# A change to a kernel

A Trainium2 kernel in Tile for eight cores. Each change is traced through the code before it is run; then its result is given, and at the end why.

## The inputs

From the reference program:

~~~python
D_MODEL = 2048
BATCH = 1
SEQ = 256
DEPTH = 1
D_MIX = D_MODEL
CONV_W = D_MIX // 2
CONV_GROUPS = 16
GLA_HEADS = 4
GLA_DV = D_MIX - CONV_W
HEAD_V = GLA_DV // GLA_HEADS
GLA_DK = GLA_DV // 2
HEAD_K = GLA_DK // GLA_HEADS
GATE_RANK = 16
GATE_TAU = 16
CHUNK = 64
CONV_K = 3
D_FF = 5632
EPS = 1e-6
D_IN = 3 * CONV_W + 2 * GLA_DK + 2 * GLA_DV + GATE_RANK
kernel_name = "hybrid_conv_gla_convffn_adaln"
_drawn_inputs = setup_float32
def setup_float32(seed: int = 0) -> dict:
    key = jax.random.key(0)
    ks = jax.random.split(key, 20)
    n = jax.random.normal
    f = jnp.float32
    L = DEPTH
    return {
        "x": n(ks[0], (BATCH, SEQ, D_MODEL), f),
        "c": n(ks[1], (BATCH, D_MODEL), f),
        "w_mod": n(ks[2], (L, D_MODEL, 6 * D_MODEL), f) * (0.5 * D_MODEL ** -0.5),
        "b_mod": 0.01 * n(ks[3], (L, 6 * D_MODEL), f),
        "mix_pre_w": 1.0 + 0.05 * n(ks[4], (L, D_MODEL), f),
        "mix_post_w": 1.0 + 0.05 * n(ks[5], (L, D_MODEL), f),
        "w_in": n(ks[6], (L, D_MODEL, D_IN), f) * D_MODEL ** -0.5,
        "conv_w": n(ks[7], (L, CONV_K, CONV_W), f) * CONV_K ** -0.5,
        "gate_w2": n(ks[8], (L, GATE_RANK, GLA_DK), f) * GATE_RANK ** -0.5,
        "gate_b": 0.01 * n(ks[9], (L, GLA_DK), f),
        "gla_norm_w": 1.0 + 0.05 * n(ks[10], (L, HEAD_V), f),
        "w_out": n(ks[11], (L, D_MIX, D_MODEL), f) * D_MIX ** -0.5,
        "ffn_pre_w": 1.0 + 0.05 * n(ks[12], (L, D_MODEL), f),
        "ffn_post_w": 1.0 + 0.05 * n(ks[13], (L, D_MODEL), f),
        "w_up": n(ks[14], (L, D_MODEL, 2 * D_FF), f) * D_MODEL ** -0.5,
        "ffn_conv_w": n(ks[15], (L, CONV_K, 2 * D_FF), f) * CONV_K ** -0.5,
        "w_down": n(ks[16], (L, D_FF, D_MODEL), f) * D_FF ** -0.5,
    }
def setup_float32(seed=0):
    import zlib
    import numpy as np
    out = dict(_drawn_inputs(seed))
    spreads = {}
    factors = {'b_mod': 3.431,
     'mix_post_w': 3.486,
     'gate_b': 8.0,
     'gla_norm_w': 7.809,
     'ffn_pre_w': 2.985,
     'ffn_post_w': 3.92}
    for name, (base, spread) in spreads.items():
        noise = np.random.default_rng([zlib.crc32(name.encode()), seed]).standard_normal(out[name].shape)
        drawn = base * np.exp(spread * noise) if base else spread * noise
        out[name] = __import__('jax').numpy.asarray(drawn.astype(out[name].dtype))
    for name, factor in factors.items():
        out[name] = (out[name] * factor).astype(out[name].dtype)
    return out
def setup_inputs():
    return {k: jnp.asarray(v).astype(jnp.bfloat16) for k, v in setup_float32(0).items()}
~~~

## The kernel

This version passes the check below.

~~~python
import numpy as np
import ml_dtypes
import concourse.bass as bass
import concourse.tile as tile
from concourse import mybir
BF = mybir.dt.bfloat16
F32 = mybir.dt.float32
ALU = mybir.AluOpType
ACTF = mybir.ActivationFunctionType
EPS = 1e-6
D = 2048
DFF = 5632
GROUPS = [list(range(8))]
QK_SCALE = 128.0 ** -0.5
def input_shard_spec():
    return {
        "w_out": (None, ("core_a", "core_b", "hbm"), None),
        "w_down": (None, ("core_a", "core_b", "hbm"), None),
    }
def _level_masks():
    j = np.arange(128)[:, None]
    i = np.arange(128)[None, :]
    m = np.zeros((128, 8, 128), np.float32)
    for l in range(7):
        b = 1 << l
        m[:, l + 1, :] = (i // (2 * b) == j // (2 * b)) & ((i // b) % 2 == 1) & ((j // b) % 2 == 0)
    m[:, 0, :] = i == j
    return (m * QK_SCALE).astype(ml_dtypes.bfloat16)
def kernel(tc, ins, outs):
    nc = tc.nc
    out = outs[0]
    V, S, P, G = nc.vector, nc.scalar, nc.tensor, nc.gpsimd
    ET = mybir.EngineType
    ident_d = nc.inline_tensor(np.eye(128, dtype=ml_dtypes.bfloat16), "ident")
    masks_d = nc.inline_tensor(_level_masks(), "lvmasks")
    sel = np.zeros((128, 240), np.float32)
    sel[np.arange(128), 112 + np.arange(128) % 16] = 1.0
    sel_d = nc.inline_tensor(sel.astype(ml_dtypes.bfloat16), "selsum")
    blk = (np.arange(128)[:, None] % 16 == np.arange(128)[None, :] % 16).astype(np.float32)
    blk_d = nc.inline_tensor(blk, "blkones")
    flag = np.zeros((8, 128, 1), np.int32)
    flag[4:] = 1
    flag_d = nc.inline_tensor(flag, "glaflag")
    from contextlib import ExitStack
    with ExitStack() as es:
        wp = es.enter_context(tc.tile_pool(name="wp", bufs=1))
        t8 = es.enter_context(tc.tile_pool(name="t8", bufs=3))
        cp = es.enter_context(tc.tile_pool(name="cp", bufs=1))
        mp = es.enter_context(tc.tile_pool(name="mp", bufs=2))
        rp = es.enter_context(tc.tile_pool(name="rp", bufs=1))
        ps = es.enter_context(tc.tile_pool(name="ps", bufs=4, space=bass.MemoryType.PSUM))
        mA_rx = rp.tile([128, 8, 4], F32, name="mA_rx")
        mB_rx = rp.tile([128, 8, 2], F32, name="mB_rx")
        mS_rx = rp.tile([128, 8, 4], F32, name="mS_rx")
        mC_rx = rp.tile([128, 8, 2], F32, name="mC_rx")
        y_rx = [rp.tile([128, 8, 256], BF, name=f"y_rx{i}") for i in range(2)]
        h_rx = rp.tile([128, 16, 256], BF, name="h_rx")
        f_rx = [t[:].rearrange("p a b -> p (a b)") for t in y_rx]
        hh_rx = [h_rx[:, 8 * i:8 * i + 8, :] for i in range(2)]
        shared = [mA_rx[:], mB_rx[:], mS_rx[:], mC_rx[:], h_rx[:]] + [t[:] for t in y_rx]
        cc = es.enter_context(tc.collective(replica_groups=GROUPS, shared_outs=shared, sems=16))
        sems = iter(cc.sems)
        es.enter_context(tc.manual_schedule(engines={ET.PE, ET.Activation, ET.SP, ET.DVE, ET.Pool}))
        def send(dst, src, **kw):
            sm = next(sems)
            inc = cc.remote_dma_broadcast_einops(dst, src, remote_sem=sm, **kw)
            cc.wait_inc(sm, inc, acquire=[dst])
        def allgather(dst, src):
            send(dst, src, repeat="R p f -> S p R f")
        chain = []
        DEPTH = 3
        SYNC = mybir.DependencyInfo(mybir.DependencyClass.Sync, mybir.DependencyReason.DATA)
        todo = []
        held = []
        def load(dst, src):
            todo.append((dst, src))
        def hold(inst):
            held.append(inst)
        def issue(n=1000):
            for dst, src in todo[:n]:
                i = nc.sync.dma_start(out=dst, in_=src)
                if len(chain) >= DEPTH:
                    tc.add_manual_dep(i.ins, chain[-DEPTH].ins.name, SYNC, reason="pace")
                while held:
                    tc.add_manual_dep(i.ins, held.pop().ins.name, SYNC, reason="send first")
                chain.append(i)
            del todo[:n]
        def small(dst, src):
            return nc.sync.dma_start(out=dst, in_=src)
        epsc = cp.tile([128, 1], F32, name="epsc")
        G.memset(epsc[:], EPS)
        def rsqrt(dst, src, scale=1.0):
            S.activation(dst, src, ACTF.Ln, bias=epsc[0:dst.shape[0], :], scale=scale)
            S.activation(dst, dst, ACTF.Exp, scale=-0.5)
        def bank(tag="b", bufs=None):
            return ps.tile([128, 512], F32, tag=tag, name=tag, **({"bufs": bufs} if bufs else {}))
        def joint():
            S.preload_act_table_set("natural_log_exp_and_others")
        def silu_set():
            S.preload_act_table(ACTF.Silu)
        ident = cp.tile([128, 128], BF, name="ident")
        identf = cp.tile([128, 128], F32, name="identf")
        masks = cp.tile([128, 8, 128], BF, name="masks")
        selt = cp.tile([128, 240], BF, name="selt")
        blkt = cp.tile([128, 128], F32, name="blkt")
        isgla = cp.tile([128, 1], mybir.dt.int32, name="isgla")
        crow = cp.tile([128, 16], BF, name="crow")
        cact = cp.tile([128, 16], BF, name="cact")
        browA = cp.tile([1, 512], BF, name="browA")
        browB = cp.tile([1, 4, 256], BF, name="browB")
        one1 = cp.tile([1, 1], BF, name="one1")
        onesD = cp.tile([128, 128], BF, name="onesD")
        onesH = cp.tile([128, 128], BF, name="onesH")
        vr1 = cp.tile([16, 128], BF, name="vr1")
        vrows = cp.tile([96, 128], BF, name="vrows")
        vecs = cp.tile([128, 96], F32, name="vecs")
        prew = cp.tile([128, 16], F32, name="prew")
        gw = cp.tile([32, 128], BF, name="gw")
        xown = cp.tile([32, 2048], BF, name="xown")
        alr = cp.tile([32, 256], BF, name="alr")
        act = cp.tile([128, 6, 256], BF, name="act")
        wA = wp.tile([128, 16, 512], BF, tag="mAC", name="wA")
        wB = wp.tile([128, 16, 768], BF, tag="mBwd", name="wB")
        win = wp.tile([128, 12544], BF, tag="winwg", name="win")
        wa = win[:, 0:256].rearrange("p (k f) -> p k f", f=16)
        wq = win[:, 256:2304].rearrange("p (k f) -> p k f", f=128)
        wk = win[:, 2304:4352].rearrange("p (k f) -> p k f", f=128)
        w1 = win[:, 4352:8448].rearrange("p (k f) -> p k f", f=256)
        w2 = win[:, 8448:12544].rearrange("p (k f) -> p k f", f=256)
        wout = wp.tile([128, 2, 2048], BF, name="wout")
        x_sb = t8.tile([128, 2, 2048], BF, tag="t8", name="x_sb")
        silu_set()
        xv = ins["x"][0].rearrange("(h p) d -> p h d", p=128)
        load(x_sb[:, 0, :], xv[:, 0, :])
        load(x_sb[:, 1, :], xv[:, 1, :])
        issue()
        S.dma_start(out=crow[:], in_=ins["c"][0].rearrange("(p k) -> p k", k=16))
        S.dma_start(out=ident[:], in_=ident_d[:, :])
        pid = nc.sync.partition_id()
        r4 = nc.sync.snap(pid % 4)
        isg = nc.sync.snap(pid // 4)
        offa = nc.sync.snap(r4 * (256 - 128 * isg) + isg * 3072)
        offb = nc.sync.snap(r4 * (256 - 128 * isg) + isg * (3584 - 128) + 128)
        off1 = nc.sync.snap(r4 * 256 + isg * 3072 + 1024)
        off2 = nc.sync.snap(r4 * 256 + isg * 3072 + 2048)
        mod = ins["w_mod"][0].rearrange("(p k) n -> p k n", k=16)
        bmod = ins["b_mod"]
        small(browA[:], bmod[:, bass.ds(pid * 512, 512)])
        for i in range(4):
            load(wA[:, 4 * i:4 * i + 4, :], mod[:, 4 * i:4 * i + 4, bass.ds(pid * 512, 512)])
        wi = ins["w_in"][0].rearrange("(k p) n -> p k n", p=128)
        load(wa, wi[:, :, 6144:6160])
        for w_, o_, n_ in ((wq, offa, 128), (wk, offb, 128), (w1, off1, 256), (w2, off2, 256)):
            for i in range(2):
                load(w_[:, 8 * i:8 * i + 8, :], wi[:, 8 * i:8 * i + 8, bass.ds(o_, n_)])
        for i in range(2):
            load(wout[:, i, :], ins["w_out"][0][i * 128:(i + 1) * 128, :])
        for slot, q in ((0, 0), (1, 2), (2, 1)):
            for i in range(2):
                load(wB[:, 8 * i:8 * i + 8, slot * 256:(slot + 1) * 256],
                     mod[:, 8 * i:8 * i + 8, bass.ds(pid * 256 + 4096 + 2048 * q, 256)])
        G.memset(one1[:], 1.0)
        G.memset(onesD[:], 1.0 / 2048)
        G.memset(onesH[:], 1.0 / 256)
        G.memset(alr[:], 1.0)
        G.memset(vrows[:], 0.0)
        G.memset(act[0:64, 5, :], 0.0)
        rows = lambda nm: ins[nm][0].rearrange("(t p) -> t p", p=128)
        fcw = ins["ffn_conv_w"][0]
        S.dma_start(out=vr1[:], in_=rows("mix_pre_w"))
        issue(5)
        small(gw[0:16, :], ins["gate_w2"][0][:, bass.ds(r4 * 128, 128)])
        small(gw[16:17, :], ins["gate_b"][:, bass.ds(r4 * 128, 128)])
        issue(1)
        def smalls():
            issue(3)
            small(masks[:], masks_d[:, :, :])
            small(vrows[48:50, :], rows("gla_norm_w"))
            small(vrows[50:56, :], ins["conv_w"][0][:, bass.ds(r4 * 256, 256)].rearrange("k (t p) -> k t p", p=128))
            issue(1)
            small(vrows[0:16, :], rows("mix_post_w"))
            small(vrows[16:32, :], rows("ffn_pre_w"))
            small(vrows[32:48, :], rows("ffn_post_w"))
            issue(1)
            for g in range(2):
                small(vrows[56 + 15 * g:71 + 15 * g, :],
                      fcw[:, bass.ds(pid * 704 + g * DFF, 640)].rearrange("k (t p) -> k t p", p=128))
                small(vrows[86:89, 64 * g:64 * g + 64], fcw[:, bass.ds(pid * 704 + g * DFF + 640, 64)])
            issue(1)
            small(isgla[:], flag_d[bass.ds(pid, 1), :, :].rearrange("o p f -> (o p) f"))
            small(browB[:, 0:3, :],
                  bmod[:, 4096:4096 + 6144].rearrange("o (q f) -> o q f", q=3)[:, :, bass.ds(pid * 256, 256)])
            issue(5)
            for h in range(2):
                small(xown[16 * h:16 * h + 16, :], ins["x"][0][bass.ds(pid * 16 + 128 * h, 16), :])
            issue(2)
        xn = t8.tile([128, 2, 2048], BF, tag="t8", name="xn")
        sq = t8.tile([128, 2, 2048], BF, tag="t8", name="sq")
        ssx = cp.tile([128, 2], F32, name="ssx")
        rsx = cp.tile([128, 2], F32, name="rsx")
        ssp = cp.tile([128, 2, 2], F32, name="ssp")
        XC = 1152
        for h in range(2):
            S.activation(sq[:, h, 0:XC], x_sb[:, h, 0:XC], ACTF.Square, accum_out=ssp[:, h, 0:1])
            V.scalar_tensor_tensor(sq[:, h, XC:], x_sb[:, h, XC:], 1.0, x_sb[:, h, XC:], ALU.mult, ALU.mult,
                                   accum_out=ssp[:, h, 1:2])
            V.tensor_tensor(ssx[:, h:h + 1], ssp[:, h, 0:1], ssp[:, h, 1:2], ALU.add)
            if h == 0:
                S.activation(cact[:], crow[:], ACTF.Silu)
                joint()
                rsqrt(rsx[:, 0:1], ssx[:, 0:1], 1.0 / D)
                V.tensor_scalar(xn[:, 0, :], x_sb[:, 0, :], rsx[:, 0:1], None, ALU.mult)
        rsqrt(rsx[:, 1:2], ssx[:, 1:2], 1.0 / D)
        V.tensor_scalar(xn[:, 1, :], x_sb[:, 1, :], rsx[:, 1:2], None, ALU.mult)
        xnT = t8.tile([128, 16, 256], BF, tag="t8", name="xnT")
        def mod_cols(w, c0, brow, ncol, krange, acc):
            for k in krange:
                if k == 0:
                    for j in range(ncol):
                        P.matmul(acc[:, j:j + 1], brow(j), one1[:], start=(j == 0), stop=False, skip_group_check=True)
                for j in range(ncol):
                    P.matmul(acc[:, j:j + 1], w[:, k, c0 + j * 128:c0 + (j + 1) * 128], cact[:, k:k + 1],
                             start=False, stop=(k == 15), skip_group_check=True)
        def mod_res(acc, ncol, nm):
            res = cp.tile([128, ncol], F32, name=nm)
            i = V.tensor_copy(res[:], acc[:, 0:ncol])
            return res, i
        accA = bank()
        bA = lambda j: browA[0:1, j * 128:(j + 1) * 128]
        for h in range(2):
            for q in range(4):
                b = ps.tile([128, 4, 128], BF, tag="tr", name="tr", bufs=2)
                for t in range(4):
                    dt_ = 4 * q + t
                    P.transpose(b[:, t, :], xn[:, h, dt_ * 128:(dt_ + 1) * 128], ident[:])
                dst = xnT[:, 4 * q:4 * q + 4, h * 128:(h + 1) * 128]
                if q % 2 == 0:
                    V.tensor_copy(dst, b[:])
                else:
                    S.copy(dst, b[:])
            if h == 0:
                mod_cols(wA, 0, bA, 4, range(0, 4), accA)
        bv1 = ps.tile([128, 16], BF, tag="tr", name="trv1", bufs=2)
        P.transpose(bv1[:, 0:16], vr1[:], ident[0:16, 0:16])
        V.tensor_copy(prew[:], bv1[:, 0:16])
        mod_cols(wA, 0, bA, 4, range(4, 16), accA)
        mA, mA_copy = mod_res(accA, 4, "mA")
        allgather(mA_rx[:], mA[:])
        hold(mA_copy)
        smalls()
        def late_vectors():
            bv = ps.tile([128, 96], BF, tag="tr", name="trv", bufs=2)
            P.transpose(bv[:, 0:96], vrows[:], ident[0:96, 0:96])
            V.tensor_copy(vecs[:], bv[:, 0:96])
        xT = cp.tile([128, 2, 2, 8, 16], F32, name="xT")
        def own_x():
            V.tensor_copy(identf[:], ident[:])
            bx = bank()
            for j in range(2):
                for c in range(8):
                    t, pos = 2 * c + j, 8 * j + c
                    P.matmul(bx[:, pos * 32:(pos + 1) * 32], xown[:, t * 128:(t + 1) * 128], ident[0:32, 0:32],
                             start=True, stop=True)
            S.copy(xT[:].rearrange("p h a b c -> p (a b) h c"), bx[:].rearrange("p (q h c) -> p q h c", h=2, c=16))
        def dummy(n, w=256):
            bd = ps.tile([128, 512], F32, tag="s", name="dummy", bufs=2)
            for _ in range(n):
                P.matmul(bd[:, 0:w], onesD[:], hdum[:, 0:w], start=True, stop=True)
        preA = cp.tile([128, 16], F32, name="preA")
        V.scalar_tensor_tensor(preA[:], mA_rx[:, 4:8, :].rearrange("p a b -> p (a b)"), 1.0, prew[:],
                               ALU.add, ALU.mult)
        shm = mA_rx[:, 0:4, :].rearrange("p a b -> p (a b)")
        hT = t8.tile([128, 16, 256], BF, tag="t8", name="hT")
        for t in range(16):
            if t % 3 == 2:
                S.activation(hT[:, t, :], xnT[:, t, :], ACTF.Identity, bias=shm[:, t:t + 1], scale=preA[:, t:t + 1])
            else:
                V.tensor_scalar(hT[:, t, :], xnT[:, t, :], preA[:, t:t + 1], shm[:, t:t + 1], ALU.mult, ALU.add)
        def proj(dst, w, c0, m):
            for k in range(16):
                P.matmul(dst, w[:, k, c0:c0 + m], hT[:, k, :], start=(k == 0), stop=(k == 15))
                yield
        def run(g, n=1000):
            for _ in range(n):
                if next(g, 0) == 0:
                    return
        def seq(*gs):
            for g in gs:
                for _ in g:
                    yield 1
        ba = bank()
        run(seq(proj(ba[0:16, 0:256], wa, 0, 16)))
        V.tensor_copy(alr[0:16, :], ba[0:16, 0:256])
        bq = bank()
        run(seq(proj(bq[:, 0:256], wq, 0, 128)))
        bg = bank()
        P.matmul(bg[:, 0:256], gw[0:17, :], alr[0:17, :], start=True, stop=True)
        run(seq(proj(bq[:, 256:512], wk, 0, 128)))
        z = t8.tile([128, 256], F32, tag="m2", name="z", bufs=6)
        zn = t8.tile([128, 256], F32, tag="m2", name="zn", bufs=6)
        ga = cp.tile([128, 256], F32, name="ga")
        S.copy(z[:], bg[:, 0:256])
        V.scalar_tensor_tensor(zn[:], z[:], -1.0, z[:], ALU.mult, ALU.min)
        S.activation(zn[:], zn[:], ACTF.Exp)
        S.activation(zn[:], zn[:], ACTF.Ln, bias=1.0)
        V.scalar_tensor_tensor(ga[:], z[:], 0.0, zn[:], ALU.min, ALU.subtract)
        S.activation(ga[:], ga[:], ACTF.Exp, scale=1.0 / 16)
        qk = cp.tile([128, 2, 256], BF, name="qk")
        S.copy(qk[:, 0, :], bq[:, 0:256])
        S.copy(qk[:, 1, :], bq[:, 256:512])
        silu_set()
        b1 = bank()
        b2 = bank()
        drip = seq(proj(b1[:, 0:256], w1, 0, 128), proj(b1[:, 256:512], w1, 128, 128))
        drip2 = seq(proj(b2[:, 0:256], w2, 0, 128), proj(b2[:, 256:512], w2, 128, 128))
        S_sb = cp.tile([128, 8, 2, 128], BF, name="S_sb")
        qp = cp.tile([128, 256], BF, name="qp")
        kq = cp.tile([128, 256], BF, name="kq")
        vc = cp.tile([128, 2, 256], BF, name="vc")
        vt = cp.tile([128, 2, 256], BF, name="vt")
        Ts = [ga]
        V.tensor_tensor(qp[:], qk[:, 0, :], ga[:], ALU.mult)
        G.tensor_copy(kq[:], qk[:, 1, :])
        lev = [ps.tile([128, 2, 2, 128], F32, tag="s", name=f"lev{i}", bufs=2) for i in range(4)]
        def smm(l, lhs, rhs):
            for h in range(2):
                P.matmul(lev[l // 2][:, l % 2, h, :], lhs[:, h * 128:(h + 1) * 128],
                         rhs[:, h * 128:(h + 1) * 128], start=True, stop=True)
        def step(n):
            run(drip, n)
        step(8)
        smm(0, qk[:, 1, :], qk[:, 0, :])
        for l in range(7):
            if l == 4:
                run(drip)
                S.copy(vc[:, 0, :], b1[:, 0:256])
                S.copy(vc[:, 1, :], b1[:, 256:512])
            if l < 4:
                run(drip, 6)
            else:
                run(drip2, 6)
            if l == 6:
                bt = ps.tile([128, 2, 256], BF, tag="tr", name="trvt", bufs=2)
                for h in range(2):
                    for t in range(2):
                        P.transpose(bt[:, h, t * 128:(t + 1) * 128], vc[:, t, h * 128:(h + 1) * 128], ident[:])
                S.copy(vt[:], bt[:])
            smm(l + 1, kq, qp)
            B = 1 << l
            nb = 256 // (2 * B)
            qv = qp[:].rearrange("p (n t b) -> p n t b", t=2, b=B)
            kv = kq[:].rearrange("p (n t b) -> p n t b", t=2, b=B)
            tv = Ts[l][:].rearrange("p (n t) -> p n t", t=2)
            V.tensor_tensor(qv[:, :, 1, :], qv[:, :, 1, :], tv[:, :, 0].unsqueeze(2).to_broadcast([128, nb, B]), ALU.mult)
            G.tensor_tensor(kv[:, :, 0, :], kv[:, :, 0, :], tv[:, :, 1].unsqueeze(2).to_broadcast([128, nb, B]), ALU.mult)
            if l < 6:
                T2 = cp.tile([128, nb], F32, name=f"T{l}")
                V.tensor_tensor(T2[:], tv[:, :, 0], tv[:, :, 1], ALU.mult)
                Ts.append(T2)
            if l % 2 == 0:
                i = l // 2
                V.tensor_tensor(S_sb[:, 2 * i:2 * i + 2, :, :], lev[i][:],
                                masks[:, 2 * i:2 * i + 2, :].unsqueeze(2).to_broadcast([128, 2, 2, 128]), ALU.mult)
        run(drip2)
        late_vectors()
        sr = cp.tile([128, 2, 256], BF, name="sr")
        S.activation(sr[:].rearrange("p a b -> p (a b)"), b2[:], ACTF.Silu)
        joint()
        u = t8.tile([128, 2, 256], F32, tag="m2", name="u", bufs=6)
        cv = t8.tile([128, 2, 256], F32, tag="m2", name="cv", bufs=6)
        V.tensor_tensor(u[:].rearrange("p a b -> p (a b)"), vc[:].rearrange("p a b -> p (a b)"), b2[:], ALU.mult)
        for t in range(2):
            S.activation(cv[:, t, :], u[:, t, :], ACTF.Copy, scale=vecs[:, 54 + t:55 + t])
        b128 = bank()
        P.matmul(b128[:, 0:128], kq[:, 0:128], qp[:, 128:256], start=True, stop=True)
        S128 = cp.tile([128, 128], BF, name="S128")
        V.tensor_scalar(S128[:], b128[:, 0:128], QK_SCALE, None, ALU.mult)
        bo = bank()
        osq = cp.tile([128, 512], BF, name="osq")
        bss = bank()
        for h in range(2):
            for d in range(2):
                o_ = bo[:, h * 256 + d * 128: h * 256 + (d + 1) * 128]
                for l in range(8):
                    P.matmul(o_, vt[:, h, d * 128:(d + 1) * 128], S_sb[:, l, h, :], start=(l == 0),
                             stop=(l == 7 and h == 0))
                if h == 1:
                    P.matmul(o_, vt[:, 0, d * 128:(d + 1) * 128], S128[:], start=False, stop=True)
            S.activation(osq[:, h * 256:(h + 1) * 256], bo[:, h * 256:(h + 1) * 256], ACTF.Square)
        for h in range(2):
            for d in range(2):
                P.matmul(bss[:, h * 128:(h + 1) * 128], onesH[:], osq[:, h * 256 + d * 128:h * 256 + (d + 1) * 128],
                         start=(d == 0), stop=(d == 1))
        rso = cp.tile([128, 256], F32, name="rso")
        og = cp.tile([128, 2, 256], BF, name="og")
        yg = cp.tile([128, 2, 256], BF, name="yg")
        y = cp.tile([128, 2, 256], BF, name="y")
        ysend = [t8.tile([128, 8, 16, 16], BF, tag="ys", name=f"ys{i}", bufs=2) for i in range(2)]
        def half(h):
            return slice(h * 128, h * 128 + 128)
        def conv_mix(h):
            lo, hs = h * 128, half(h)
            for t in range(2):
                for sft, kk in ((1, 1), (2, 0)):
                    a = max(lo, sft)
                    V.scalar_tensor_tensor(cv[:, t, a:lo + 128], u[:, t, a - sft:lo + 128 - sft],
                                           vecs[:, 50 + 2 * kk + t:51 + 2 * kk + t], cv[:, t, a:lo + 128],
                                           ALU.mult, ALU.add)
            V.tensor_tensor(y[:, :, hs], qk[:, :, hs], cv[:, :, hs], ALU.mult)
            for d in range(2):
                V.scalar_tensor_tensor(og[:, d, hs], bo[:, h * 256 + d * 128:h * 256 + (d + 1) * 128],
                                       vecs[:, 48 + d:49 + d], sr[:, d, hs], ALU.mult, ALU.mult)
        def gla_mix(h):
            hs = half(h)
            V.tensor_tensor(yg[:, :, hs], og[:, :, hs], rso[:, hs].unsqueeze(1).to_broadcast([128, 2, 128]), ALU.mult)
            V.copy_predicated(y[:, :, hs], isgla[:].unsqueeze(2).to_broadcast([128, 2, 128]), yg[:, :, hs])
        def w_out(h):
            for q in range(4):
                b = bank("s", 2) if q % 2 else bank()
                for a in range(4):
                    pos = 4 * q + a
                    dt_ = 2 * (pos % 8) + pos // 8
                    for f in range(2):
                        P.matmul(b[:, a * 128:(a + 1) * 128], wout[:, f, dt_ * 128:(dt_ + 1) * 128], y[:, f, half(h)],
                                 start=(f == 0), stop=(f == 1))
                dst = ysend[h][:, :, 4 * q:4 * q + 4, :].rearrange("p r a t -> p a r t")
                src = b[:].rearrange("p (a r t) -> p a r t", a=4, t=16)
                if q % 2 == 1 or h == 0:
                    i = S.copy(dst, src)
                else:
                    V.tensor_copy(dst, src)
            if h == 0:
                hold(i)
            send(y_rx[h][:], ysend[h][:].rearrange("p r a b -> p r (a b)"), rearrange="R p S f -> S p R f")
        conv_mix(0)
        for h in range(2):
            rsqrt(rso[:, half(h)], bss[:, half(h)])
        gla_mix(0)
        conv_mix(1)
        gla_mix(1)
        w_out(0)
        issue(2)
        accB = bank()
        mod_cols(wB, 0, lambda j: browB[0:1, 0, j * 128:(j + 1) * 128], 2, range(16), accB)
        mB, _ = mod_res(accB, 2, "mB")
        allgather(mB_rx[:], mB[:])
        w_out(1)
        accS = bank("s", 2)
        mod_cols(wB, 256, lambda j: browB[0:1, 2 - j // 2, (j % 2) * 128:(j % 2 + 1) * 128], 4, range(16), accS)
        mS, _ = mod_res(accS, 4, "mS")
        allgather(mS_rx[:], mS[:])
        own_x()
        wdn = wp.tile([128, 6, 2048], BF, tag="mBwd", name="wdn")
        wug = wp.tile([128, 16, 704], BF, tag="winwg", name="wug")
        wuv = wp.tile([128, 16, 704], BF, name="wuv")
        wC = wp.tile([128, 16, 256], BF, tag="mAC", name="wC")
        wu = ins["w_up"][0].rearrange("(k p) n -> p k n", p=128)
        for c0, c1 in ((0, 256), (256, 512), (512, 704)):
            for k in range(0, 16, 8):
                load(wuv[:, k:k + 8, c0:c1], wu[:, k:k + 8, bass.ds(pid * 704 + DFF + c0, c1 - c0)])
                load(wug[:, k:k + 8, c0:c1], wu[:, k:k + 8, bass.ds(pid * 704 + c0, c1 - c0)])
        for i in range(2):
            load(wC[:, 8 * i:8 * i + 8, :], mod[:, 8 * i:8 * i + 8, bass.ds(pid * 256 + 10240, 256)])
        wd = ins["w_down"][0]
        V.memset(wdn[0:64, 5, :], 0.0)
        for f in range(5):
            load(wdn[:, f, :], wd[f * 128:(f + 1) * 128, :])
        load(wdn[64:128, 5, :], wd[640:704, :])
        issue()
        small(selt[:], sel_d[:, :])
        small(blkt[:], blk_d[:, :])
        small(browB[:, 3, :], bmod[:, bass.ds(pid * 256 + 10240, 256)])
        v3 = lambda ap: ap.rearrange("p (a b) -> p a b", b=16)
        bc_d = lambda t_: t_[:].rearrange("p a b -> p (a b)").unsqueeze(2).to_broadcast([128, 16, 16])
        bc_t = lambda ap: ap.unsqueeze(1).to_broadcast([128, 16, 16])
        jc = lambda ap: ap.rearrange("p c j -> p j c")
        vjc = lambda c0: vecs[:, c0:c0 + 16].rearrange("p (c j) -> p j c", j=2)
        gm = cp.tile([128, 2, 8], F32, name="gm")
        f2A = cp.tile([128, 2, 8], F32, name="f2A")
        shf = cp.tile([128, 2, 8], F32, name="shf")
        x1 = [cp.tile([128, 16, 16], F32, name=f"x1{h}") for h in range(2)]
        x1t = [cp.tile([128, 256], F32, name=f"x1t{h}") for h in range(2)]
        def stats(src, tag):
            s2 = cp.tile([128, 16, 16], BF, name=f"s2{tag}")
            S.activation(s2[:], src, ACTF.Square)
            bs = bank()
            for t in range(16):
                P.matmul(bs[:, 0:16], onesD[:], s2[:, t, :], start=(t == 0), stop=(t == 15))
            rs = cp.tile([128, 16], F32, name=f"rs{tag}")
            rsqrt(rs[:], bs[:, 0:16])
            return rs
        bsum = [None, None]
        ry = [None, None]
        for h in range(2):
            bsum[h] = bank()
            for s in range(8):
                P.matmul(bsum[h][:, 0:256], ident[:], y_rx[h][:, s, :], start=(s == 0), stop=(s == 7))
            ry[h] = stats(v3(bsum[h][:, 0:256]), f"y{h}")
            if h == 0:
                V.tensor_tensor(gm[:], jc(mB_rx[:]), vjc(0), ALU.mult)
                V.scalar_tensor_tensor(f2A[:], jc(mS_rx[:, :, 0:2]), 1.0, vjc(16), ALU.add, ALU.mult)
                V.tensor_copy(shf[:], jc(mS_rx[:, :, 2:4]))
            X = x1[h][:]
            V.tensor_tensor(X, v3(bsum[h][:, 0:256]), bc_d(gm), ALU.mult)
            V.tensor_tensor(X, X, bc_t(ry[h][:]), ALU.mult)
            V.tensor_tensor(X, X, xT[:, h, :, :, :].rearrange("p a b c -> p (a b) c"), ALU.add)
            r2 = stats(X, f"x{h}")
            h2 = t8.tile([128, 16, 16], F32, tag="m2", name="h2", bufs=6)
            h2b = cp.tile([128, 16, 16], BF, name=f"h2b{h}")
            V.tensor_tensor(h2[:], X, bc_d(f2A), ALU.mult)
            V.tensor_tensor(h2[:], h2[:], bc_t(r2[:]), ALU.mult)
            V.tensor_tensor(h2b[:], h2[:], bc_d(shf), ALU.add)
            allgather(hh_rx[h], h2b[:].rearrange("p a b -> p (a b)"))
        silu_set()
        bt1 = bank()
        for h in range(2):
            for j in range(2):
                P.matmul(bt1[:, h * 256 + j * 128:h * 256 + (j + 1) * 128],
                         x1[h][:, j * 8:(j + 1) * 8, :].rearrange("p c t -> p (c t)"), identf[:], start=True, stop=True)
            S.copy(x1t[h][:], bt1[:, h * 256:(h + 1) * 256])
        kpos = lambda k: (k % 2) * 8 + k // 2
        def hk(k, h=None):
            p_ = kpos(k)
            r_ = slice(0, 16) if h is None else slice(8 * h, 8 * h + 8)
            return h_rx[:, r_, p_ * 16:(p_ + 1) * 16]
        def conv_tile(b, vcol, step_, nm):
            wv = [vecs[:, vcol + step_ * i:vcol + step_ * i + 1] for i in range(3)]
            a_ = mp.tile([128, 256], F32, name=nm)
            S.activation(a_[:], b, ACTF.Copy, scale=wv[2])
            V.scalar_tensor_tensor(a_[:, 1:], b[:, 0:255], wv[1], a_[:, 1:], ALU.mult, ALU.add)
            V.scalar_tensor_tensor(a_[:, 2:], b[:, 0:254], wv[0], a_[:, 2:], ALU.mult, ALU.add)
            return a_
        def gate(t, b):
            ag = conv_tile(b[:, 0:256], 56 + t, 5, "ag")
            av = conv_tile(b[:, 256:512], 71 + t, 5, "av")
            sg = mp.tile([128, 256], F32, name="sg")
            S.activation(sg[:], ag[:], ACTF.Silu)
            V.tensor_tensor(act[:, t, :], sg[:], av[:], ALU.mult)
        bp = [bank(), bank()]
        for h in range(2):
            for k in range(16):
                for t in range(2):
                    for half, w in ((0, wug), (1, wuv)):
                        o_ = half * 256 + h * 128
                        P.matmul(bp[t][:, o_:o_ + 128], w[:, k, t * 128:(t + 1) * 128], hk(k, h),
                                 start=(k == 0 and half == 0 and h == 0), stop=(k == 15), skip_group_check=True)
        gate(0, bp[0])
        gate(1, bp[1])
        b = bank()
        for k in range(16):
            P.matmul(b[0:64, 0:256], wug[:, k, 640:704], hk(k), start=(k == 0), stop=(k == 15), skip_group_check=True)
            P.matmul(b[64:128, 0:256], wuv[:, k, 640:704], hk(k), start=(k == 0), stop=(k == 15), skip_group_check=True)
        at = conv_tile(b[:, 0:256], 86, 1, "ag")
        sg = mp.tile([128, 256], F32, name="sg")
        S.activation(sg[64:128, :], at[0:64, :], ACTF.Silu)
        V.tensor_tensor(act[64:128, 5, :], sg[64:128, :], at[64:128, :], ALU.mult)
        for t in range(2, 5):
            b = bank()
            for half, w in ((0, wug), (1, wuv)):
                for k in range(16):
                    P.matmul(b[:, half * 256:(half + 1) * 256], w[:, k, t * 128:(t + 1) * 128], hk(k),
                             start=(k == 0), stop=(k == 15))
            gate(t, b)
        joint()
        accC = bank()
        mod_cols(wC, 0, lambda j: browB[0:1, 3, j * 128:(j + 1) * 128], 2, range(16), accC)
        mC, _ = mod_res(accC, 2, "mC")
        allgather(mC_rx[:], mC[:])
        fsend = [t8.tile([128, 2048], BF, tag="ys", name=f"fs{c}", bufs=2) for c in range(2)]
        gfB = cp.tile([128, 256], F32, name="gfB")
        def down(h, c):
            b = bank()
            for f in range(6):
                P.matmul(b[:], act[:, f, h * 128:(h + 1) * 128], wdn[:, f, c * 512:(c + 1) * 512],
                         start=(f == 0), stop=(f == 5))
            if c % 2 == 0:
                V.tensor_copy(fsend[h][:, c * 512:(c + 1) * 512], b[:])
            else:
                S.copy(fsend[h][:, c * 512:(c + 1) * 512], b[:])
        def fx(h, c0, c1):
            send(f_rx[h][:, c0 * 512:c1 * 512], fsend[h][:, c0 * 512:c1 * 512], rearrange="R (S t) f -> S (R t) f")
        def gfprep():
            gfp = cp.tile([128, 2, 8], F32, name="gfp")
            V.tensor_tensor(gfp[:], jc(mC_rx[:]), vjc(32), ALU.mult)
            gfl = t8.tile([128, 2, 8, 16], F32, tag="m2", name="gfl", bufs=6)
            V.tensor_copy(gfl[:], gfp[:].unsqueeze(3).to_broadcast([128, 2, 8, 16]))
            bgf = bank()
            for j in range(2):
                P.matmul(bgf[:, j * 128:(j + 1) * 128], gfl[:, j, :, :].rearrange("p c t -> p (c t)"), identf[:],
                         start=True, stop=True)
            S.copy(gfB[:], bgf[:, 0:256])
        def zsum(h, b, cs):
            for c in cs:
                P.matmul(b[:, 0:256], selt[:, 112 - c * 16:240 - c * 16], f_rx[h][:, c * 256:(c + 1) * 256],
                         start=(c == 0), stop=(c == 7))
        def final(h, bz):
            fsq = cp.tile([128, 256], BF, name=f"fsq{h}")
            ssf = cp.tile([128, 1], F32, name=f"ssf{h}")
            S.activation(fsq[:], bz[:, 0:256], ACTF.Square, accum_out=ssf[:])
            zg = t8.tile([128, 256], F32, tag="m2", name="zg", bufs=6)
            V.tensor_tensor(zg[:], bz[:, 0:256], gfB[:], ALU.mult)
            bst = bank()
            P.matmul(bst[:, 0:1], blkt[:], ssf[:], start=True, stop=True)
            rsf = cp.tile([128, 1], F32, name=f"rsf{h}")
            rsqrt(rsf[:], bst[:, 0:1], 1.0 / D)
            fin = cp.tile([128, 256], BF, name=f"fin{h}")
            V.scalar_tensor_tensor(fin[:], zg[:], rsf[:], x1t[h][:], ALU.mult, ALU.add)
            o_rx = hh_rx[h]
            send(o_rx, fin[:].rearrange_multi_partition("(c t) f -> c t f", c=8), repeat="R c t f -> S (R t) c f")
            nc.sync.dma_start(out=out[0, h * 128:(h + 1) * 128, :].rearrange("t (c f) -> t c f", c=8), in_=o_rx)
        for c in range(4):
            down(0, c)
            if c % 2 == 1:
                fx(0, c - 1, c + 1)
            if c == 1:
                gfprep()
        for c in range(2):
            down(1, c)
            fx(1, c, c + 1)
        bz0 = bank("s", 2)
        zsum(0, bz0, range(8))
        down(1, 2)
        fx(1, 2, 3)
        final(0, bz0)
        down(1, 3)
        fx(1, 3, 4)
        bz1 = bank("s", 2)
        zsum(1, bz1, range(8))
        final(1, bz1)
~~~

## The check

Each version is built for the chip and then run in the instruction-level simulator with its race detector on. The run must end, and the outputs must be finite and agree with the reference within bounds. A version can fail by a data race, a semaphore race, a deadlock, NaN or inf, wrong values, a read of memory that it has not written, or a refusal by the build. The simulator fills memory that was never written with NaN and refuses most reads of bytes that still belong to an earlier tile. Tile gives a tile its slot at its first write; tiles of one tag take their slots in the order in which the code first writes them, while other ready work may be reordered; a deadlock over slots is found when the kernel is built. The race detector takes semaphore waits and drains, with what follows from them, as order. Queue order serves between TensorE's matmuls and transposes, except in the row-tile case below; on another engine it does not order a compute instruction's write after an earlier compute instruction's read, whatever the distance. It also counts as data races, when nothing orders them, two engines on one PSUM bank and 32-partition quadrant, reads included; two matmuls from different row tiles of one tiling mode into one bank and quadrant; and two Pool instructions in which different Q7 cores both read or both write the same 16 partitions, the cores being counted from each operand's start partition. A wait on an engine's compute instruction covers its earlier compute instructions. Most reads of SBUF or PSUM bytes last written under another tensor's name are refused, padding included.

## Change 1, to the kernel above

~~~diff
--- before.py
+++ after.py
@@ -58,7 +58,7 @@
         f_rx = [t[:].rearrange("p a b -> p (a b)") for t in y_rx]
         hh_rx = [h_rx[:, 8 * i:8 * i + 8, :] for i in range(2)]
         shared = [mA_rx[:], mB_rx[:], mS_rx[:], mC_rx[:], h_rx[:]] + [t[:] for t in y_rx]
-        cc = es.enter_context(tc.collective(replica_groups=GROUPS, shared_outs=shared, sems=16))
+        cc = es.enter_context(tc.collective(replica_groups=GROUPS, shared_outs=shared, sems=17))
         sems = iter(cc.sems)
         es.enter_context(tc.manual_schedule(engines={ET.PE, ET.Activation, ET.SP, ET.DVE, ET.Pool}))
         def send(dst, src, **kw):
@@ -129,7 +129,7 @@
         w2 = win[:, 8448:12544].rearrange("p (k f) -> p k f", f=256)
         wout = wp.tile([128, 2, 2048], BF, name="wout")
         x_sb = t8.tile([128, 2, 2048], BF, tag="t8", name="x_sb")
-        silu_set()
+        joint()
         xv = ins["x"][0].rearrange("(h p) d -> p h d", p=128)
         load(x_sb[:, 0, :], xv[:, 0, :])
         load(x_sb[:, 1, :], xv[:, 1, :])
@@ -190,10 +190,9 @@
             small(isgla[:], flag_d[bass.ds(pid, 1), :, :].rearrange("o p f -> (o p) f"))
             small(browB[:, 0:3, :],
                   bmod[:, 4096:4096 + 6144].rearrange("o (q f) -> o q f", q=3)[:, :, bass.ds(pid * 256, 256)])
-            issue(5)
+            issue(8)
             for h in range(2):
                 small(xown[16 * h:16 * h + 16, :], ins["x"][0][bass.ds(pid * 16 + 128 * h, 16), :])
-            issue(2)
         xn = t8.tile([128, 2, 2048], BF, tag="t8", name="xn")
         sq = t8.tile([128, 2, 2048], BF, tag="t8", name="sq")
         ssx = cp.tile([128, 2], F32, name="ssx")
@@ -205,13 +204,11 @@
             V.scalar_tensor_tensor(sq[:, h, XC:], x_sb[:, h, XC:], 1.0, x_sb[:, h, XC:], ALU.mult, ALU.mult,
                                    accum_out=ssp[:, h, 1:2])
             V.tensor_tensor(ssx[:, h:h + 1], ssp[:, h, 0:1], ssp[:, h, 1:2], ALU.add)
-            if h == 0:
-                S.activation(cact[:], crow[:], ACTF.Silu)
-                joint()
-                rsqrt(rsx[:, 0:1], ssx[:, 0:1], 1.0 / D)
-                V.tensor_scalar(xn[:, 0, :], x_sb[:, 0, :], rsx[:, 0:1], None, ALU.mult)
-        rsqrt(rsx[:, 1:2], ssx[:, 1:2], 1.0 / D)
-        V.tensor_scalar(xn[:, 1, :], x_sb[:, 1, :], rsx[:, 1:2], None, ALU.mult)
+            rsqrt(rsx[:, h:h + 1], ssx[:, h:h + 1], 1.0 / D)
+        for h in range(2):
+            V.tensor_scalar(xn[:, h, :], x_sb[:, h, :], rsx[:, h:h + 1], None, ALU.mult)
+        silu_set()
+        S.activation(cact[:], crow[:], ACTF.Silu)
         xnT = t8.tile([128, 16, 256], BF, tag="t8", name="xnT")
         def mod_cols(w, c0, brow, ncol, krange, acc):
             for k in krange:
@@ -229,7 +226,7 @@
         bA = lambda j: browA[0:1, j * 128:(j + 1) * 128]
         for h in range(2):
             for q in range(4):
-                b = ps.tile([128, 4, 128], BF, tag="tr", name="tr", bufs=2)
+                b = ps.tile([128, 4, 128], BF, tag=("tr", "s")[q // 2], name="tr", bufs=2)
                 for t in range(4):
                     dt_ = 4 * q + t
                     P.transpose(b[:, t, :], xn[:, h, dt_ * 128:(dt_ + 1) * 128], ident[:])
@@ -238,12 +235,11 @@
                     V.tensor_copy(dst, b[:])
                 else:
                     S.copy(dst, b[:])
-            if h == 0:
-                mod_cols(wA, 0, bA, 4, range(0, 4), accA)
+        joint()
         bv1 = ps.tile([128, 16], BF, tag="tr", name="trv1", bufs=2)
         P.transpose(bv1[:, 0:16], vr1[:], ident[0:16, 0:16])
         V.tensor_copy(prew[:], bv1[:, 0:16])
-        mod_cols(wA, 0, bA, 4, range(4, 16), accA)
+        mod_cols(wA, 0, bA, 4, range(0, 16), accA)
         mA, mA_copy = mod_res(accA, 4, "mA")
         allgather(mA_rx[:], mA[:])
         hold(mA_copy)
@@ -368,25 +364,27 @@
         joint()
         u = t8.tile([128, 2, 256], F32, tag="m2", name="u", bufs=6)
         cv = t8.tile([128, 2, 256], F32, tag="m2", name="cv", bufs=6)
-        V.tensor_tensor(u[:].rearrange("p a b -> p (a b)"), vc[:].rearrange("p a b -> p (a b)"), b2[:], ALU.mult)
-        for t in range(2):
-            S.activation(cv[:, t, :], u[:, t, :], ACTF.Copy, scale=vecs[:, 54 + t:55 + t])
+        for h in range(2):
+            hs = slice(h * 128, h * 128 + 128)
+            V.tensor_tensor(u[:, :, hs], vc[:, :, hs], b2[:].rearrange("p (t s) -> p t s", t=2)[:, :, hs], ALU.mult)
+            for t in range(2):
+                G.tensor_scalar(cv[:, t, hs], u[:, t, hs], vecs[:, 54 + t:55 + t], None, ALU.mult)
         b128 = bank()
         P.matmul(b128[:, 0:128], kq[:, 0:128], qp[:, 128:256], start=True, stop=True)
         S128 = cp.tile([128, 128], BF, name="S128")
         V.tensor_scalar(S128[:], b128[:, 0:128], QK_SCALE, None, ALU.mult)
-        bo = bank()
+        bos = [bank(), bank("s", 2)]
         osq = cp.tile([128, 512], BF, name="osq")
         bss = bank()
         for h in range(2):
             for d in range(2):
-                o_ = bo[:, h * 256 + d * 128: h * 256 + (d + 1) * 128]
+                o_ = bos[h][:, d * 128:(d + 1) * 128]
                 for l in range(8):
                     P.matmul(o_, vt[:, h, d * 128:(d + 1) * 128], S_sb[:, l, h, :], start=(l == 0),
                              stop=(l == 7 and h == 0))
                 if h == 1:
                     P.matmul(o_, vt[:, 0, d * 128:(d + 1) * 128], S128[:], start=False, stop=True)
-            S.activation(osq[:, h * 256:(h + 1) * 256], bo[:, h * 256:(h + 1) * 256], ACTF.Square)
+            S.activation(osq[:, h * 256:(h + 1) * 256], bos[h][:, 0:256], ACTF.Square)
         for h in range(2):
             for d in range(2):
                 P.matmul(bss[:, h * 128:(h + 1) * 128], onesH[:], osq[:, h * 256 + d * 128:h * 256 + (d + 1) * 128],
@@ -408,7 +406,7 @@
                                            ALU.mult, ALU.add)
             V.tensor_tensor(y[:, :, hs], qk[:, :, hs], cv[:, :, hs], ALU.mult)
             for d in range(2):
-                V.scalar_tensor_tensor(og[:, d, hs], bo[:, h * 256 + d * 128:h * 256 + (d + 1) * 128],
+                V.scalar_tensor_tensor(og[:, d, hs], bos[h][:, d * 128:(d + 1) * 128],
                                        vecs[:, 48 + d:49 + d], sr[:, d, hs], ALU.mult, ALU.mult)
         def gla_mix(h):
             hs = half(h)
@@ -416,7 +414,7 @@
             V.copy_predicated(y[:, :, hs], isgla[:].unsqueeze(2).to_broadcast([128, 2, 128]), yg[:, :, hs])
         def w_out(h):
             for q in range(4):
-                b = bank("s", 2) if q % 2 else bank()
+                b = ps.tile([128, 512], F32, tag="tr", name="wob", bufs=2) if q % 2 else bank()
                 for a in range(4):
                     pos = 4 * q + a
                     dt_ = 2 * (pos % 8) + pos // 8
@@ -439,7 +437,6 @@
         conv_mix(1)
         gla_mix(1)
         w_out(0)
-        issue(2)
         accB = bank()
         mod_cols(wB, 0, lambda j: browB[0:1, 0, j * 128:(j + 1) * 128], 2, range(16), accB)
         mB, _ = mod_res(accB, 2, "mB")
@@ -455,10 +452,10 @@
         wuv = wp.tile([128, 16, 704], BF, name="wuv")
         wC = wp.tile([128, 16, 256], BF, tag="mAC", name="wC")
         wu = ins["w_up"][0].rearrange("(k p) n -> p k n", p=128)
-        for c0, c1 in ((0, 256), (256, 512), (512, 704)):
-            for k in range(0, 16, 8):
-                load(wuv[:, k:k + 8, c0:c1], wu[:, k:k + 8, bass.ds(pid * 704 + DFF + c0, c1 - c0)])
-                load(wug[:, k:k + 8, c0:c1], wu[:, k:k + 8, bass.ds(pid * 704 + c0, c1 - c0)])
+        for c0, c1, st in ((0, 256, 8), (256, 704, 4)):
+            for k in range(0, 16, st):
+                load(wuv[:, k:k + st, c0:c1], wu[:, k:k + st, bass.ds(pid * 704 + DFF + c0, c1 - c0)])
+                load(wug[:, k:k + st, c0:c1], wu[:, k:k + st, bass.ds(pid * 704 + c0, c1 - c0)])
         for i in range(2):
             load(wC[:, 8 * i:8 * i + 8, :], mod[:, 8 * i:8 * i + 8, bass.ds(pid * 256 + 10240, 256)])
         wd = ins["w_down"][0]
@@ -498,13 +495,14 @@
             ry[h] = stats(v3(bsum[h][:, 0:256]), f"y{h}")
             if h == 0:
                 V.tensor_tensor(gm[:], jc(mB_rx[:]), vjc(0), ALU.mult)
-                V.scalar_tensor_tensor(f2A[:], jc(mS_rx[:, :, 0:2]), 1.0, vjc(16), ALU.add, ALU.mult)
-                V.tensor_copy(shf[:], jc(mS_rx[:, :, 2:4]))
             X = x1[h][:]
             V.tensor_tensor(X, v3(bsum[h][:, 0:256]), bc_d(gm), ALU.mult)
             V.tensor_tensor(X, X, bc_t(ry[h][:]), ALU.mult)
             V.tensor_tensor(X, X, xT[:, h, :, :, :].rearrange("p a b c -> p (a b) c"), ALU.add)
             r2 = stats(X, f"x{h}")
+            if h == 0:
+                V.scalar_tensor_tensor(f2A[:], jc(mS_rx[:, :, 0:2]), 1.0, vjc(16), ALU.add, ALU.mult)
+                V.tensor_copy(shf[:], jc(mS_rx[:, :, 2:4]))
             h2 = t8.tile([128, 16, 16], F32, tag="m2", name="h2", bufs=6)
             h2b = cp.tile([128, 16, 16], BF, name=f"h2b{h}")
             V.tensor_tensor(h2[:], X, bc_d(f2A), ALU.mult)
@@ -512,12 +510,6 @@
             V.tensor_tensor(h2b[:], h2[:], bc_d(shf), ALU.add)
             allgather(hh_rx[h], h2b[:].rearrange("p a b -> p (a b)"))
         silu_set()
-        bt1 = bank()
-        for h in range(2):
-            for j in range(2):
-                P.matmul(bt1[:, h * 256 + j * 128:h * 256 + (j + 1) * 128],
-                         x1[h][:, j * 8:(j + 1) * 8, :].rearrange("p c t -> p (c t)"), identf[:], start=True, stop=True)
-            S.copy(x1t[h][:], bt1[:, h * 256:(h + 1) * 256])
         kpos = lambda k: (k % 2) * 8 + k // 2
         def hk(k, h=None):
             p_ = kpos(k)
@@ -530,9 +522,9 @@
             V.scalar_tensor_tensor(a_[:, 1:], b[:, 0:255], wv[1], a_[:, 1:], ALU.mult, ALU.add)
             V.scalar_tensor_tensor(a_[:, 2:], b[:, 0:254], wv[0], a_[:, 2:], ALU.mult, ALU.add)
             return a_
-        def gate(t, b):
-            ag = conv_tile(b[:, 0:256], 56 + t, 5, "ag")
-            av = conv_tile(b[:, 256:512], 71 + t, 5, "av")
+        def gate(t, bg_, bv_):
+            ag = conv_tile(bg_, 56 + t, 5, "ag")
+            av = conv_tile(bv_, 71 + t, 5, "av")
             sg = mp.tile([128, 256], F32, name="sg")
             S.activation(sg[:], ag[:], ACTF.Silu)
             V.tensor_tensor(act[:, t, :], sg[:], av[:], ALU.mult)
@@ -544,8 +536,14 @@
                         o_ = half * 256 + h * 128
                         P.matmul(bp[t][:, o_:o_ + 128], w[:, k, t * 128:(t + 1) * 128], hk(k, h),
                                  start=(k == 0 and half == 0 and h == 0), stop=(k == 15), skip_group_check=True)
-        gate(0, bp[0])
-        gate(1, bp[1])
+        bt1 = bank()
+        for h in range(2):
+            for j in range(2):
+                P.matmul(bt1[:, h * 256 + j * 128:h * 256 + (j + 1) * 128],
+                         x1[h][:, j * 8:(j + 1) * 8, :].rearrange("p c t -> p (c t)"), identf[:], start=True, stop=True)
+            S.copy(x1t[h][:], bt1[:, h * 256:(h + 1) * 256])
+        for t in range(2):
+            gate(t, bp[t][:, 0:256], bp[t][:, 256:512])
         b = bank()
         for k in range(16):
             P.matmul(b[0:64, 0:256], wug[:, k, 640:704], hk(k), start=(k == 0), stop=(k == 15), skip_group_check=True)
@@ -555,28 +553,35 @@
         S.activation(sg[64:128, :], at[0:64, :], ACTF.Silu)
         V.tensor_tensor(act[64:128, 5, :], sg[64:128, :], at[64:128, :], ALU.mult)
         for t in range(2, 5):
-            b = bank()
+            b = [bank(), bank("s", 2)]
             for half, w in ((0, wug), (1, wuv)):
                 for k in range(16):
-                    P.matmul(b[:, half * 256:(half + 1) * 256], w[:, k, t * 128:(t + 1) * 128], hk(k),
-                             start=(k == 0), stop=(k == 15))
-            gate(t, b)
+                    P.matmul(b[half][:, 0:256], w[:, k, t * 128:(t + 1) * 128], hk(k), start=(k == 0), stop=(k == 15))
+            gate(t, b[0][:, 0:256], b[1][:, 0:256])
+            if t == 3:
+                accC = ps.tile([128, 512], F32, tag="tr", name="accC", bufs=2)
+                mod_cols(wC, 0, lambda j: browB[0:1, 3, j * 128:(j + 1) * 128], 2, range(16), accC)
+                mC, _ = mod_res(accC, 2, "mC")
+                allgather(mC_rx[:], mC[:])
         joint()
-        accC = bank()
-        mod_cols(wC, 0, lambda j: browB[0:1, 3, j * 128:(j + 1) * 128], 2, range(16), accC)
-        mC, _ = mod_res(accC, 2, "mC")
-        allgather(mC_rx[:], mC[:])
         fsend = [t8.tile([128, 2048], BF, tag="ys", name=f"fs{c}", bufs=2) for c in range(2)]
         gfB = cp.tile([128, 256], F32, name="gfB")
+        dbank = {}
+        def down_mm(h, c, fs, first, last):
+            if first:
+                dbank[h, c] = bank()
+            b = dbank[h, c]
+            for n, f in enumerate(fs):
+                P.matmul(b[:], act[:, f, h * 128:(h + 1) * 128], wdn[:, f, c * 512:(c + 1) * 512],
+                         start=(first and n == 0), stop=(last and n == len(fs) - 1))
+        def down_out(h, c):
+            b = dbank[h, c]
+            m = c * 512 + 256
+            V.tensor_copy(fsend[h][:, c * 512:m], b[:, 0:256])
+            S.copy(fsend[h][:, m:(c + 1) * 512], b[:, 256:512])
         def down(h, c):
-            b = bank()
-            for f in range(6):
-                P.matmul(b[:], act[:, f, h * 128:(h + 1) * 128], wdn[:, f, c * 512:(c + 1) * 512],
-                         start=(f == 0), stop=(f == 5))
-            if c % 2 == 0:
-                V.tensor_copy(fsend[h][:, c * 512:(c + 1) * 512], b[:])
-            else:
-                S.copy(fsend[h][:, c * 512:(c + 1) * 512], b[:])
+            down_mm(h, c, range(6), True, True)
+            down_out(h, c)
         def fx(h, c0, c1):
             send(f_rx[h][:, c0 * 512:c1 * 512], fsend[h][:, c0 * 512:c1 * 512], rearrange="R (S t) f -> S (R t) f")
         def gfprep():
@@ -593,12 +598,14 @@
             for c in cs:
                 P.matmul(b[:, 0:256], selt[:, 112 - c * 16:240 - c * 16], f_rx[h][:, c * 256:(c + 1) * 256],
                          start=(c == 0), stop=(c == 7))
-        def final(h, bz):
+        def final_a(h, bz):
             fsq = cp.tile([128, 256], BF, name=f"fsq{h}")
             ssf = cp.tile([128, 1], F32, name=f"ssf{h}")
             S.activation(fsq[:], bz[:, 0:256], ACTF.Square, accum_out=ssf[:])
             zg = t8.tile([128, 256], F32, tag="m2", name="zg", bufs=6)
             V.tensor_tensor(zg[:], bz[:, 0:256], gfB[:], ALU.mult)
+            return ssf, zg
+        def final_b(h, ssf, zg, parts):
             bst = bank()
             P.matmul(bst[:, 0:1], blkt[:], ssf[:], start=True, stop=True)
             rsf = cp.tile([128, 1], F32, name=f"rsf{h}")
@@ -606,24 +613,39 @@
             fin = cp.tile([128, 256], BF, name=f"fin{h}")
             V.scalar_tensor_tensor(fin[:], zg[:], rsf[:], x1t[h][:], ALU.mult, ALU.add)
             o_rx = hh_rx[h]
-            send(o_rx, fin[:].rearrange_multi_partition("(c t) f -> c t f", c=8), repeat="R c t f -> S (R t) c f")
-            nc.sync.dma_start(out=out[0, h * 128:(h + 1) * 128, :].rearrange("t (c f) -> t c f", c=8), in_=o_rx)
-        for c in range(4):
+            n = 8 // parts
+            for i in range(parts):
+                cs = slice(i * n, i * n + n)
+                send(o_rx[:, cs, :], fin[i * n * 16:(i + 1) * n * 16, :].rearrange_multi_partition("(c t) f -> c t f", c=n),
+                     repeat="R c t f -> S (R t) c f")
+            for i in range(parts):
+                cs = slice(i * n, i * n + n)
+                (nc.sync, nc.scalar)[i].dma_start(
+                    out=out[0, h * 128:(h + 1) * 128, i * n * 256:(i + 1) * n * 256].rearrange("t (c f) -> t c f", c=n),
+                    in_=o_rx[:, cs, :])
+        for c in range(2):
+            down_mm(0, c, (0, 1, 2, 3, 5), True, False)
+        for c in range(2):
+            down_mm(0, c, (4,), False, True)
+            down_out(0, c)
+        fx(0, 0, 2)
+        gfprep()
+        for c in range(2, 4):
             down(0, c)
-            if c % 2 == 1:
-                fx(0, c - 1, c + 1)
-            if c == 1:
-                gfprep()
-        for c in range(2):
-            down(1, c)
-            fx(1, c, c + 1)
+        fx(0, 2, 4)
+        down(1, 0)
+        fx(1, 0, 1)
+        down(1, 1)
+        fx(1, 1, 2)
         bz0 = bank("s", 2)
         zsum(0, bz0, range(8))
+        sa = final_a(0, bz0)
         down(1, 2)
         fx(1, 2, 3)
-        final(0, bz0)
+        final_b(0, *sa, 1)
         down(1, 3)
         fx(1, 3, 4)
         bz1 = bank("s", 2)
         zsum(1, bz1, range(8))
-        final(1, bz1)
+        sb = final_a(1, bz1)
+        final_b(1, *sb, 2)
~~~

### Trace

1. The diff by hunk, without judgement.
- `sems=17`, was 16.
- The first table load becomes `joint()`. In `smalls()`, `issue(5)` becomes `issue(8)` and the closing `issue(2)` goes.
- Norm: both `rsqrt` calls run first, then both `xn` scalings, then `silu_set()` and `cact`.
- Transposes: tag `tr` for q 0,1 and `s` for q 2,3; `joint()` follows; all sixteen k of `accA` run after them.
- Conv: `u` by halves on DVE, first `cv` product on Pool. `bo` becomes `bos` in tags `b` and `s`.
- `w_out`: odd q uses tag `tr`. The `issue(2)` after `w_out(0)` goes.
- `w_up` loads: two column blocks, k steps 8 and 4.
- `f2A`, `shf` and `bt1` move later.
- `gate` takes two APs; t 2..4 use two banks; `accC` moves into t == 3, tag `tr`.
- `down` is split into `down_mm` and `down_out`; `final` into `final_a` and `final_b`, with the last send in two parts.

2. Semaphores. Each `send` takes `next(sems)`. Sends: mA, y0, mB, y1, mS, hh0, hh1, mC make 8. The `fx` calls are (0,0,2), (0,2,4), (1,0,1), (1,1,2), (1,2,3), (1,3,4): 6. `final_b(0, *sa, 1)` makes 1 and `final_b(1, *sb, 2)` makes 2. The total is 17, matching `sems=17`.

3. Load queue. The paced loads sit in `todo` until `issue(n)` takes the first n. After the x loads are flushed, the entries are `wA` 4, `wa` 1, four w_in pieces of 2 each = 8, `wout` 2, `wB` 3 slots of 2 = 6. Total 21. Before the change the takes were 5, 1, then 3, 1, 1, 1, 5, 2 in `smalls()` and 2 after `w_out(0)`: 21, so the old count agrees.
After the change the takes are 5 + 1 + 3 + 1 + 1 + 1 + 8 = 20. Entry 21 stays behind.

4. Which entry is left, and who reads it? The `wB` entries run over `((0, 0), (1, 2), (2, 1))` with i = 0, 1. The last is slot 2, i = 1: `wB[:, 8:16, 512:768]`. The next `issue()` in the code is the full one after the `wdn` loads.
Between them, `accB` reads `mod_cols(wB, 0, ..., 2, ...)`, columns 0:256, which are loaded. Then `mod_cols(wB, 256, ..., 4, range(16), accS)` reads columns `256 + j*128`. For j = 0 that is 256:384; for j = 2, 512:640; for j = 3, 640:768. At k = 0..7 these came with slot 2, i = 0. At k = 8, j = 2 the stationary operand is `wB[:, 8, 512:640]`, which no earlier instruction writes. No memset covers `wB`; its only writers are the six loads. So sixteen matmuls (k 8..15, j 2 and 3) read bytes that nothing has written.

5. Could the late load be ordered before these matmuls? It is traced after them, so the dependence recorded is write after read: the load waits for the matmuls. `wB` is the first tile of tag `mBwd`, so no older tile gave those bytes data either. The read is of unwritten memory on every core and every schedule. The values, if taken, feed `mS` columns 2 and 3, then `shf`, `h2b` and the whole feed-forward part.

6. Does the build stop earlier over the `mBwd` slot? `V.memset(wdn[0:64, 5, :], 0.0)` is traced before `issue()`, and it needs `wB` released, which now includes the late load. That load sits on SP and needs the load three back in `chain`, the held `S.copy` of `w_out(0)`, and the `accS` matmuls. The matmuls need `cact`, `browB` and an `s` bank, all from work before the memset on DVE. `wB` already has its slot. The load can therefore go while DVE stands at the memset, and then the slot frees. The printed lines form no cycle.

7. PSUM tags. The slots are b 4, tr 2, s 2: eight banks of 2 KiB, and the Trainium skill gives eight banks per partition. The BF transposes use 1 KiB each. `bos[1]` in `s` follows `lev[0..3]`, whose last reader is the masked multiply at l = 6, traced earlier. `accS` then takes another `s` slot, and the odd `w_out` banks in `tr` follow `trv`. These close.

8. `down_out` splits one bank: DVE reads `b[:, 0:256]`, ACT reads `b[:, 256:512]`. Can they meet? The Trainium skill's PSUM page says two engines on one bank and quadrant collide, reads against reads included. Both name the same tile, and the builder orders any same-bank pair of two engines within a tensor, so one waits for the other.

9. `down_mm(0, c, (0, 1, 2, 3, 5), True, False)` starts at f = 0 over 512 columns; the later `(4,)` has start false on the same bank. c = 0 and c = 1 hold separate `b` slots, so neither clears the other's written bits. The sum over six f is complete.

10. Pool work: `G.tensor_scalar(cv[:, t, hs], u[:, t, hs], vecs[:, 54 + t:55 + t], ...)` has SBUF operands only, all starting at partition 0, so each core keeps its own sixteen partitions. `u` and `vecs` come from DVE beforehand, and the semaphores follow from the tiles. `conv_mix(0)` reads columns up to 127, covered by h = 0.

11. Rest. `w_up` blocks 0:256 and 256:704, with k in steps 8 and 4, cover all 704 columns and sixteen k. `final_b(1, *sb, 2)` sends `fin` rows 0:64 and 64:128 to c 0:4 and 4:8. The table order, `joint()` for Ln and Exp and `silu_set()` before `cact`, holds. `f2A` and `shf` are written before the instructions for `h2` and `h2b` read them.

12. Weighing: steps 3 to 5 give a fault that is certain on any schedule, a TensorE read of `wB[:, 8:16, 512:768]` before any write. Step 6 finds no earlier build stop. NaN downstream would be the consequence of the same read, so the expected first report is a read of memory never written.

Verdict before the run: it reads memory that it has not written, or goes out of bounds (chance of passing: 3 in 100).

### Result

The version read memory that it had not written, or went out of bounds.

~~~text
concourse.bass_interp.WorkerFailure: Worker process crashed during simulation: 1 (exit code 1), 2 (exit code 1), 3 (exit code 1), 4 (exit code 1), 5 (exit code 1), 6 (exit code 1), 7 (exit code 1), 8 (exit code 1)
Worker 1 raised RuntimeError: Attempt to read data for sbuf tensor wB_148 (id: 36) accessed memory that's uninitialized
(The other workers' errors are in this exception's `raised`, and on stderr.)
~~~

## Trying a fix

Steps 3 to 5 found it: `wB_148` is the tile `wB`, whose 21st queue entry, slice `wB[:, 8:16, 512:768]`, is left over by `issue(8)` and read by `accS`. The takes need nine there; eight was the slip. Taking it in `smalls()` keeps the dropped `issue(2)` calls dropped.

~~~diff
--- before.py
+++ after.py
@@ -191,5 +191,5 @@
             small(browB[:, 0:3, :],
                   bmod[:, 4096:4096 + 6144].rearrange("o (q f) -> o q f", q=3)[:, :, bass.ds(pid * 256, 256)])
-            issue(8)
+            issue(9)
             for h in range(2):
                 small(xown[16 * h:16 * h + 16, :], ins["x"][0][bass.ds(pid * 16 + 128 * h, 16), :])
~~~

The takes become 5 + 1 + 3 + 1 + 1 + 1 + 9 = 21, so all six `wB` loads are traced before `accB` and `accS`. The extra load waits only for the load three back, and `wB` is the first tile of its tag, so no cycle or space is added. The remaining risk is a fault that the crash hid, in the 17 sends, the split last send or the moved PSUM banks; steps 6 to 11 hold for them. Chance of passing: 84 in 100.

The patched version passed the check.

The run confirms that the 21st load was the fault and that no hidden fault fails the check; it was not run on a chip. `issue(9)` cures the fault and gives up no part of the change, only leaving one load fewer for the later full drain. `issue(1)` before `accB` would also serve, at the cost of restoring part of a dropped call. The change's other hunks passed together, none tested alone.

## Why change 1 failed

A load that is deferred in `todo` is no instruction until a call of `issue` takes it, and Tile can order a reader only after a write that is traced before it. The first half is the kernel's own queue code; the second is how Tile tracks dependences. Before the change the last call of `issue(2)`, after `w_out(0)`, took the two remaining entries just before `accB` and `accS`.

A chip would be harmed too (not run): by the code, the matmuls would multiply whatever those SBUF bytes held, and the wrong sums would pass through `mS` and `shf` into the result.

The trace in hindsight. The forecast before the change was right, and steps 3 to 5 decided it. Recounted, their numbers hold, as do the 17 sends in step 2 and the eight banks in step 7. One detail of step 7 is loose: not every BF transpose tile uses 1 KiB, since `trv1` and `trv` use 32 and 192 bytes per partition, which still fit one bank. The result settles the doubt of step 6: the build finished and the simulator reached the read, so the late load made no slot cycle. The pass of the patched version supports, for the simulator only, the closings of steps 7 to 11, since those lines are the same there. Step 8 rested on the builder's ordering of two engines within one PSUM tensor, not on a printed wait.

To carry over. When a change edits the counts that drain a deferred load queue, add up the entries and the takes again, and find who reads the entries left over before the call that takes them.
